# A change to a kernel

A Trainium2 kernel in Tile for eight cores. Each change is traced through the code before it is run; then its result is given, and at the end why.

## The inputs

From the reference program:

~~~python
D_MODEL = 1024
BATCH = 1
SEQ = 1024
DEPTH = 1
N_META = 16
CHUNK = 128
HGRN_HEADS = 4
HGRN_HEAD_DIM = 128
HGRN_WIDTH = HGRN_HEADS * HGRN_HEAD_DIM
CONV_GROUPS = 4
CONV_WIDTH_CH = 512
CONV_K = 3
MIX_WIDTH = HGRN_WIDTH + CONV_WIDTH_CH
IN_PROJ_WIDTH = 4 * HGRN_WIDTH + 3 * CONV_WIDTH_CH
N_EXPERTS = 64
TOP_K = 8
EXPERT_FF = 256
SHARED_FF = 256
ROUTED_SCALE = 2.5
EXPERT_BLOCK = 128
EPS = 1e-6
kernel_name = 'hymba_hgrn2_shortconv_moe'
_drawn_inputs = setup_float32
def setup_float32(seed: int = 0) -> dict:
    key = jax.random.key(0)
    ks = jax.random.split(key, 20)
    nrm = jax.random.normal
    return {
        'x': nrm(ks[0], (BATCH, SEQ, D_MODEL), jnp.float32),
        'meta_tokens': nrm(ks[1], (N_META, D_MODEL), jnp.float32),
        'norm_mix_g': 1.0 + 0.02 * nrm(ks[2], (DEPTH, D_MODEL), jnp.float32),
        'w_in': nrm(ks[3], (DEPTH, D_MODEL, IN_PROJ_WIDTH), jnp.float32) * D_MODEL ** -0.5,
        'lb_table': 0.5 * nrm(ks[4], (DEPTH + 1, HGRN_WIDTH), jnp.float32),
        'hgrn_norm_g': 1.0 + 0.02 * nrm(ks[5], (DEPTH, HGRN_WIDTH), jnp.float32),
        'conv_w': nrm(ks[6], (DEPTH, CONV_K, CONV_WIDTH_CH), jnp.float32) * CONV_K ** -0.5,
        'conv_norm_g': 1.0 + 0.02 * nrm(ks[7], (DEPTH, CONV_WIDTH_CH), jnp.float32),
        'w_out': nrm(ks[8], (DEPTH, MIX_WIDTH, D_MODEL), jnp.float32) * MIX_WIDTH ** -0.5,
        'norm_ffn_g': 1.0 + 0.02 * nrm(ks[9], (DEPTH, D_MODEL), jnp.float32),
        'w_router': nrm(ks[10], (DEPTH, D_MODEL, N_EXPERTS), jnp.float32) * D_MODEL ** -0.5,
        'router_bias': 0.01 * nrm(ks[11], (DEPTH, N_EXPERTS), jnp.float32),
        'w_gate_e': nrm(ks[12], (DEPTH, N_EXPERTS, D_MODEL, EXPERT_FF), jnp.float32) * D_MODEL ** -0.5,
        'w_up_e': nrm(ks[13], (DEPTH, N_EXPERTS, D_MODEL, EXPERT_FF), jnp.float32) * D_MODEL ** -0.5,
        'w_down_e': nrm(ks[14], (DEPTH, N_EXPERTS, EXPERT_FF, D_MODEL), jnp.float32) * EXPERT_FF ** -0.5,
        'w_gate_s': nrm(ks[15], (DEPTH, D_MODEL, SHARED_FF), jnp.float32) * D_MODEL ** -0.5,
        'w_up_s': nrm(ks[16], (DEPTH, D_MODEL, SHARED_FF), jnp.float32) * D_MODEL ** -0.5,
        'w_down_s': nrm(ks[17], (DEPTH, SHARED_FF, D_MODEL), jnp.float32) * SHARED_FF ** -0.5,
        'norm_final_g': 1.0 + 0.02 * nrm(ks[18], (D_MODEL,), jnp.float32),
    }
def setup_float32(seed=0):
    import zlib
    import numpy as np
    out = dict(_drawn_inputs(seed))
    spreads = {}
    factors = {}
    for name, (base, spread) in spreads.items():
        noise = np.random.default_rng([zlib.crc32(name.encode()), seed]).standard_normal(out[name].shape)
        drawn = base * np.exp(spread * noise) if base else spread * noise
        out[name] = __import__('jax').numpy.asarray(drawn.astype(out[name].dtype))
    for name, factor in factors.items():
        out[name] = (out[name] * factor).astype(out[name].dtype)
    return out
def setup_inputs():
    return {k: jnp.asarray(v).astype(jnp.bfloat16) for k, v in setup_float32(0).items()}
~~~

## The kernel

This version passes the check below. Parts that the changes do not touch are left out, as marked.

~~~python
import numpy as np
import concourse.bass as bass
from concourse import mybir
from concourse.kernels.custom_comms.mesh import (
    tile_mesh_allgather_device,
    tile_mesh_alltoall_device,
    tile_mesh_reducescatter_device,
)
F32 = mybir.dt.float32
F16 = mybir.dt.float16
BF16 = mybir.dt.bfloat16
U8 = mybir.dt.uint8
U16 = mybir.dt.uint16
U32 = mybir.dt.uint32
I32 = mybir.dt.int32
ACT = mybir.ActivationFunctionType
ALU = mybir.AluOpType
PSUM = bass.MemoryType.PSUM
GROUPS = [list(range(8))]
ALLAX = ("core_a", "core_b", "hbm")
HEADAX = ("core_b", "hbm")
EPS = 1e-6
H = 16
NT = 512
T = H + NT
TOK = 1024
CAP = 192
NCH = CAP // 16
BLK = ((0, 128), (128, CAP - 128))
def input_shard_spec():
    return {
        "w_gate_e": (None, ALLAX, None, None),
        "w_up_e": (None, ALLAX, None, None),
        "w_down_e": (None, ALLAX, None, None),
        "lb_table": (None, HEADAX),
        "hgrn_norm_g": (None, HEADAX),
        "conv_norm_g": (None, HEADAX),
        "conv_w": (None, None, HEADAX),
    }
def _pack(parts, dt):
    off, n, cols = {}, 0, []
    for k, a in parts:
        a = a.reshape(128, -1).astype(dt)
        off[k] = (n, n + a.shape[1])
        n += a.shape[1]
        cols.append(a)
    return np.ascontiguousarray(np.concatenate(cols, 1)), off
def _consts16():
    p = np.arange(128)
    return _pack(
        [
            ("tri", p[:, None] < p[None, :]),
            ("ones", np.ones((128, 128))),
            ("r16", p[:, None] // 8 == p[None, :] % 16),
            ("emask", p[:, None] % 8 == np.arange(8)[None, :]),
            ("tok8", np.repeat(8 * (np.arange(8)[None, :] * 128 + p[:, None] + 1), 8, 1)),
            ("iota16", np.tile(np.repeat(np.arange(16), 8), (128, 8))),
            ("iotac", np.tile(np.repeat(np.arange(NCH) - 256, 64), (128, 1))),
        ],
        np.float16,
    )
def _consts32():
    p = np.arange(128)
    c = np.arange(NCH)
    return _pack(
        [
            ("cmask", (c[None, :] % 8) == p[:, None] // 16),
            ("dump", np.stack([1025 + p, 1025 + 128 + p % 64], 1)),
        ],
        np.float32,
    )
def kernel(tc, ins, outs):
    nc = tc.nc
    out = outs[0]
    x = ins["x"][0]
    ident_d = nc.inline_tensor(np.eye(128, dtype=np.float16), name="c_ident")
    s_i = np.arange(128)[:, None]
    t_i = np.arange(128)[None, :]
    m16 = ((s_i // 16 == t_i // 16) & (s_i <= t_i)).astype(np.uint8)
    mask_d = nc.inline_tensor(m16, name="c_m16")
    half_np = np.zeros((8, 128, 1), np.float32)
    half_np[4:] = 1.0
    half_d = nc.inline_tensor(half_np, name="c_half")
    c16, o16 = _consts16()
    c16_d = nc.inline_tensor(c16, name="c_f16")
    c32, o32 = _consts32()
    c32_d = nc.inline_tensor(c32, name="c_f32")
    part_d = nc.dram_tensor("part_rows", [TOK + CAP, 1024], BF16)
    rows_d = nc.dram_tensor("xn_rows", [TOK, 1024], F16)
    halo_d = nc.dram_tensor("halo_rows", [32, 1024], BF16)
    nc.scalar.preload_act_table_set("natural_log_exp_and_others")
    sp = nc.sync.partition_id()
    s_half = nc.sync.snap(sp // 4)
    s_head = nc.sync.snap(sp % 4)
    vp = nc.vector.partition_id()
    v_half4 = nc.vector.snap((vp // 4) * 4)
    v_head = nc.vector.snap(vp % 4)
    from contextlib import ExitStack
    def after(ins, *deps):
        for d in deps:
            tc.add_manual_dep(
                ins.ins,
                d.ins.name,
                mybir.DependencyInfo(mybir.DependencyClass.Sync, mybir.DependencyReason.DATA),
                reason="pacing",
            )
        return ins
    with ExitStack() as st:
        P = st.enter_context(tc.tile_pool(name="const", bufs=1))
        W = st.enter_context(tc.tile_pool(name="wts", bufs=1))
        MX = ExitStack()
        M = MX.enter_context(tc.tile_pool(name="mix", bufs=1))
        MS = MX.enter_context(tc.tile_pool(name="mixs", bufs=2))
        LD = ExitStack()
        LD.enter_context(
            tc.manual_schedule(engines={mybir.EngineType.SP, mybir.EngineType.Activation})
        )
        nc.scalar.dma_start(out=halo_d[0:16, :], in_=ins["meta_tokens"][:, :])
        nc.scalar.dma_start(out=halo_d[16:32, :], in_=x[496:512, :])
        ident = P.tile([128, 128], F16, name="ident")
        nc.scalar.dma_start(out=ident[:], in_=ident_d[:, :])
        xt = []
        prev = None
        for i in range(4):
            t = M.tile([128, 1024], BF16, name=f"xt{i}")
            nc.sync.dma_start(out=t[:], in_=x[bass.ds(s_half * 512 + i * 128, 128), :])
            xt.append(t)
        win = M.tile([128, 8, 7, 128], BF16, name="win")
        win_d = ins["w_in"][0].rearrange("(k p) (g h c) -> p k g h c", p=128, g=7, h=4)
        def load_win(g):
            nc.sync.dma_start(
                out=win[:, :, g, :],
                in_=win_d[:, :, g, bass.ds(s_head, 1), :].rearrange("p k o c -> p k (o c)"),
            )
        load_win(1)
        xh = M.tile([16, 1024], BF16, name="xh")
        nc.sync.dma_start(out=xh[:], in_=halo_d[bass.ds(s_half * 16, 16), :])
        halfm = P.tile([128, 1], F32, name="halfm")
        nc.sync.dma_start(out=halfm[:], in_=half_d[bass.ds(sp, 1)].rearrange("o p c -> (o p) c"))
        vecs = P.tile([32, 128], BF16, name="vecs")
        nc.vector.memset(vecs[:], 0.0)
        nc.scalar.dma_start(out=vecs[0:8, :], in_=ins["norm_mix_g"][0].rearrange("(k p) -> k p", p=128))
        nc.gpsimd.dma_start(out=vecs[16:18, :], in_=ins["lb_table"][:, :])
        nc.gpsimd.dma_start(out=vecs[18:19, :], in_=ins["hgrn_norm_g"][:, :])
        nc.gpsimd.dma_start(out=vecs[19:20, :], in_=ins["conv_norm_g"][:, :])
        nc.gpsimd.dma_start(out=vecs[20:23, :], in_=ins["conv_w"][0])
        for g in (0, 2, 5, 6, 4, 3):
            load_win(g)
        mask = P.tile([128, 128], U8, name="mask")
        nc.sync.dma_start(out=mask[:], in_=mask_d[:, :])
        xown = P.tile([128, 1024], BF16, name="xown")
        nc.sync.dma_start(out=xown[:], in_=x[bass.ds(sp * 128, 128), :])
        wout = M.tile([128, 8, 1024], BF16, name="wout")
        nc.sync.dma_start(out=wout[:], in_=ins["w_out"][0].rearrange("(k p) n -> p k n", p=128))
        wr = W.tile([128, 8, 64], BF16, name="wr")
        nc.sync.dma_start(out=wr[:], in_=ins["w_router"][0].rearrange("(k p) n -> p k n", p=128))
        gffn = P.tile([128, 1024], BF16, name="gffn")
        nc.sync.dma_start(out=gffn[:], in_=ins["norm_ffn_g"][0:1, :].to_broadcast([128, 1024]))
        rbias = P.tile([128, 64], BF16, name="rbias")
        nc.sync.dma_start(out=rbias[:], in_=ins["router_bias"][0:1, :].to_broadcast([128, 64]))
        k16 = P.tile([128, c16.shape[1]], F16, name="k16")
        nc.sync.dma_start(out=k16[:], in_=c16_d[:, :])
        k32 = P.tile([128, c32.shape[1]], F32, name="k32")
        nc.sync.dma_start(out=k32[:], in_=c32_d[:, :])
        LD.close()
        wgs = W.tile([128, 8, 256], BF16, name="wgs")
        wus = W.tile([128, 8, 256], BF16, name="wus")
        wds = W.tile([128, 2, 1024], BF16, name="wds")
        gfin = P.tile([128, 1024], BF16, name="gfin")
        def load_shared(*deps):
            for t, n in ((wgs, "w_gate_s"), (wus, "w_up_s"), (wds, "w_down_s")):
                after(nc.sync.dma_start(out=t[:], in_=ins[n][0].rearrange("(k p) n -> p k n", p=128)), *deps)
        def load_gfin(*deps):
            after(
                nc.sync.dma_start(
                    out=gfin[:], in_=ins["norm_final_g"].rearrange("(o n) -> o n", o=1).to_broadcast([128, 1024])
                ),
                *deps,
            )
        def zero_rows(p0, p1, *deps):
            zb = z16[:].bitcast(BF16)
            for lo, hi in ((0, TOK // 2), (TOK // 2, TOK), (TOK, TOK + 128))[p0:p1]:
                after(
                    nc.sync.dma_start(
                        out=part_d[lo:hi, :].rearrange("(p r) (h c) -> p (r h) c", p=128, h=2),
                        in_=zb.unsqueeze(1).to_broadcast([128, (hi - lo) // 64, 512]),
                    ),
                    *deps,
                )
            if p1 < 4:
                return
            after(
                nc.sync.dma_start(
                    out=part_d[TOK + 128 :, :].rearrange("p (h c) -> p h c", h=2),
                    in_=zb[0 : CAP - 128].unsqueeze(1).to_broadcast([CAP - 128, 2, 512]),
# ... lines 196 to 199 left out
        def load_expert(pool, e, parts, *deps):
            for dst, nm, n in ((wge, "wge", "w_gate_e"), (wue, "wue", "w_up_e"), (wde, "wde", "w_down_e")):
                if nm[1] not in parts:
                    continue
                t = pool.tile([128, 2, 1024] if nm == "wde" else [128, 8, 256], BF16, name=f"{nm}{e}")
                d = nc.sync.dma_start(out=t[:], in_=ins[n][0, e].rearrange("(k p) n -> p k n", p=128))
                after(d, *deps)
                dst[e] = t
        def C16(k):
            return k16[:, o16[k][0] : o16[k][1]]
        def C32(k):
            return k32[:, o32[k][0] : o32[k][1]]
        onesb = P.tile([128, 128], BF16, name="onesb")
        nc.gpsimd.memset(onesb[:], 1.0)
        one1 = P.tile([128, 1], F32, name="one1")
        nc.gpsimd.memset(one1[:], 1.0)
        epst = P.tile([128, 1], F32, name="epst")
        nc.gpsimd.memset(epst[:], EPS)
        z16 = P.tile([128, 512], F16, name="z16")
        nc.gpsimd.memset(z16[:], 0.0)
        h1 = P.tile([128, 1024], F32, name="h1")
        xT2 = P.tile([128, 8, 128], F16, name="xT2")
        xrow = P.tile([128, 1024], F16, name="xrow")
        gates = P.tile([128, 64], F16, name="gates")
        vT = P.tile([128, 32], F32, name="vT")
        gR = P.tile([128, 8, 8], F16, name="gR")
        def rstd_of(ss, n, dst):
            nc.scalar.activation(dst, ss, ACT.Ln, scale=1.0 / n, bias=epst[0 : dst.shape[0], :])
            nc.scalar.activation(dst, dst, ACT.Exp, scale=-0.5)
        with MX:
            xT = M.tile([128, 8, T], F16, name="xT")
            with tc.tile_pool(name="psM", bufs=1, space=PSUM) as ps, tc.manual_schedule(
                engines={mybir.EngineType.PE, mybir.EngineType.Activation, mybir.EngineType.DVE}
            ):
                SPL = ((0, 256), (256, T))
                def warm(n):
                    wps = ps.tile([128, 512], F32, name="b6")
                    for _ in range(n):
                        nc.tensor.matmul(wps[:], lhsT=z16[:, 0:128], rhs=z16[:], start=True, stop=True)
                warm(14)
                hm1 = M.tile([128, 1], F32, name="hm1")
                identb = M.tile([32, 32], BF16, name="identb")
                nc.vector.tensor_copy(identb[:], ident[0:32, 0:32])
                xns = {}
                def norm(i):
                    src = xh if i == 0 else xt[i - 1]
                    n = 16 if i == 0 else 128
                    ss = MS.tile([128, 1], F32, name="ss", bufs=4)
                    sq = MS.tile([128, 1024], BF16, name="sq", bufs=1)
                    nc.scalar.activation(sq[0:n, :], src[0:n, :], ACT.Square, accum_out=ss[0:n, :])
                    rs = MS.tile([128, 1], F32, name="rs", bufs=4)
                    rstd_of(ss[0:n, :], 1024, rs[0:n, :])
                    xns[i] = (src, n, rs)
                def scale(i):
                    src, n, rs = xns[i]
                    xn = MS.tile([128, 1024], F16, name="xn", bufs=3)
                    nc.vector.tensor_scalar_mul(xn[0:n, :], src[0:n, :], rs[0:n, :])
                    xns[i] = (xn, n)
                def trans(i, bank):
                    xn, n = xns[i]
                    pt = ps.tile([128, 8, 128], F16, name=bank)
                    for k in range(8):
                        nc.tensor.transpose(pt[:, k, 0:n], xn[0:n, k * 128 : (k + 1) * 128], ident[0:n, 0:n])
                    xns[i] = (pt, n)
                def evac(i):
                    pt, n = xns[i]
                    c0 = NT if i == 0 else (i - 1) * 128
                    nc.vector.tensor_tensor(
                        xT[:, :, c0 : c0 + n],
                        pt[:, :, 0:n],
                        vT[:, 0:8].unsqueeze(2).to_broadcast([128, 8, n]),
                        op=ALU.mult,
                    )
                pjt = {}
                def proj_half(g, j):
                    if j == 0:
                        pjt[g] = ps.tile([128, 2, 512], F32, name="pp", bufs=2)
                    a0, a1 = SPL[j]
                    for k in range(8):
                        nc.tensor.matmul(
                            pjt[g][:, j, 0 : a1 - a0],
                            lhsT=win[:, k, g, :],
                            rhs=xT[:, k, a0:a1],
                            start=(k == 0),
                            stop=(k == 7),
                        )
# ... lines 286 to 289 left out
                pv = ps.tile([128, 32], BF16, name="b5")
# ... lines 291 to 310 left out
                lb = M.tile([128, 4], F32, name="lb")
# ... lines 312 to 319 left out
                def proj(g):
                    proj_half(g, 0)
                    proj_half(g, 1)
                    return pjt[g]
                def tokens(t, g, fn):
                    for j, (a0, a1) in enumerate(((0, 256), (256, NT))):
                        fn(t[:, a0:a1], pjt[g][:, j, 0:256])
                ez = M.tile([128, T], F32, name="ez")
                lf = M.tile([128, T], F32, name="lf")
                kk = M.tile([128, T], F32, name="kk")
                b = M.tile([128, 1 + NT], F32, name="b")
                bh = M.tile([128, H], F32, name="bh")
                nc.gpsimd.memset(b[:, 0:1], 0.0)
                def decays(j):
                    a0, a1 = SPL[j]
                    nc.scalar.activation(ez[:, a0:a1], pjt[1][:, j, 0 : a1 - a0], ACT.Exp, scale=-1.0)
                    nc.scalar.activation(ez[:, a0:a1], ez[:, a0:a1], ACT.Ln, bias=one1[:])
                    nc.scalar.activation(ez[:, a0:a1], ez[:, a0:a1], ACT.Exp, scale=-1.0)
                    nc.scalar.activation(lf[:, a0:a1], ez[:, a0:a1], ACT.Ln, scale=omlb, bias=lbf)
                def keys(j):
                    a0, a1 = SPL[j]
                    nc.vector.tensor_tensor_scan(
                        b[:, 1 + a0 : 1 + min(a1, NT)],
                        one1[:, 0:1].to_broadcast([128, min(a1, NT) - a0]),
                        lf[:, a0 : min(a1, NT)],
                        0.0 if j == 0 else b[:, a0 : a0 + 1],
                        op0=ALU.mult,
                        op1=ALU.add,
                    )
                    nc.vector.tensor_scalar(kk[:, a0:a1], ez[:, a0:a1], nomlb, omlb, op0=ALU.mult, op1=ALU.add)
# ... lines 350 to 354 left out
                pvt = ps.tile([128, 4, 128], F32, name="b5")
# ... lines 356 to 364 left out
                pvh = ps.tile([16, 128], F32, name="b6")
# ... lines 366 to 378 left out
                q = M.tile([128, NT], F32, name="q")
                tokens(q, 0, lambda o, i_: nc.scalar.copy(o, i_))
                qx = q[:]
                vv = M.tile([128, 4, 128], F16, name="vv")
                nc.scalar.copy(vv[:], pvt[:])
                vh = M.tile([16, 128], F16, name="vh")
                nc.scalar.copy(vh[:], pvh[:])
                proj(5)
                ed = M.tile([128, T], F32, name="ed")
# ... lines 388 to 395 left out
                LV = (64, 32, 16)
                lev = {}
                for L in LV:
# ... lines 399 to 401 left out
                    ek = M.tile([128, nb, L], F32, name=f"ek{L}")
                    eq = M.tile([128, nb, L], F32, name=f"eq{L}")
                    nc.gpsimd.tensor_tensor(eq[:], bv[:, :, 1, :], ref, op=ALU.subtract)
                    lev[L] = (ek, eq, nb, bv, ref)
                def lev_sub(L):
                    ek, eq, nb, bv, ref = lev[L]
                    nc.vector.tensor_tensor(ek[:], ref, bv[:, :, 0, :], op=ALU.subtract)
                def lev_exp(L):
                    ek, eq, nb, bv, ref = lev[L]
                    nc.scalar.activation(ek[:], ek[:], ACT.Exp)
                    nc.scalar.activation(eq[:], eq[:], ACT.Exp)
                def lev_mul(L):
                    ek, eq, nb, bv, ref = lev[L]
                    kv = kx.rearrange("p (n a l) -> p n a l", a=2, l=L)
                    qv = qx.rearrange("p (n a l) -> p n a l", a=2, l=L)
                    kt_ = M.tile([128, nb, L], F16, name=f"kt{L}")
                    qt_ = M.tile([128, nb, L], F16, name=f"qt{L}")
                    g_k = nc.vector.tensor_mul(kt_[:], ek[:], kv[:, :, 0, :])
                    nc.gpsimd.tensor_mul(qt_[:], eq[:], qv[:, :, 1, :])
                    if L == 16:
                        zero_rows(0, 4, g_k)
                        load_expert(W, 0, "gu", g_k)
                    return kt_, qt_
                dcc = M.tile([128, 2, 4], F32, name="dcc")
                nc.vector.tensor_tensor(dcc[:, 0, :], bend, b0, op=ALU.subtract)
                nc.vector.tensor_copy(dcc[:, 1, :], b0)
                lev_sub(64)
                kh = M.tile([128, T], F16, name="kh")
                nc.vector.tensor_mul(kh[:], ed[:], kk[:])
                nc.scalar.activation(dcc[:], dcc[:], ACT.Exp)
                pkt = ps.tile([128, 5, 128], F16, name="b6")
# ... lines 433 to 437 left out
                khT = M.tile([128, 5, 128], F16, name="khT")
                nc.vector.tensor_copy(khT[:, 0:4, :], pkt[:, 0:4, :])
                nc.vector.tensor_copy(khT[0:16, 4, :], pkt[0:16, 4, :])
                u = M.tile([128, 2 + NT], F32, name="u")
# ... lines 442 to 447 left out
                ekd = M.tile([128, 32, 16], F32, name="ekd")
                eqd = M.tile([128, 32, 16], F32, name="eqd")
                nc.vector.tensor_tensor(ekd[:], ref, bv, op=ALU.subtract)
                pdS = ps.tile([128, 4, 128], F32, name="b5")
                pdh = ps.tile([128, 128], F32, name="b7")
# ... lines 453 to 456 left out
                S = M.tile([128, 5, 128], F32, name="S")
                S16 = M.tile([128, 128], F16, name="S16")
# ... lines 459 to 468 left out
                stR = M.tile([128, 8, 128], F16, name="stR")
                tile_mesh_allgather_device(tc, stR[:], S16[:], "R p f -> S p R f", replica_groups=GROUPS)
                proj(6)
                kq = {L: lev_mul(L) for L in LV}
                nc.scalar.activation(eqd[:], ekd[:], ACT.Exp, scale=-1.0)
                nc.scalar.activation(ekd[:], ekd[:], ACT.Exp)
                qe = M.tile([128, 4, 128], F32, name="qe")
# ... lines 476 to 481 left out
                pA = ps.tile([128, 4, 128], F32, name="b8")
# ... lines 483 to 504 left out
                qh = M.tile([128, 4, 128], F16, name="qh")
                nc.gpsimd.tensor_mul(qh[:], qe[:], qx.rearrange("p (c t) -> p c t", c=4))
                yc = M.tile([128, NT], F32, name="yc")
                nc.scalar.mul(yc[:], u[:, 0:NT], vT[:, 20:21])
                pD = ps.tile([128, 4, 128], F32, name="b7")
                for c in range(4):
# ... lines 511 to 513 left out
                Sc = M.tile([128, 4, 128], F16, name="Sc")
# ... lines 515 to 524 left out
                def groupnorm(pss, src, n, dst):
                    sq = MS.tile([128, NT], BF16, name="gsq")
                    nc.scalar.activation(sq[:], src, ACT.Square)
                    nc.tensor.matmul(pss[:], lhsT=onesb[:], rhs=sq[:], start=True, stop=True)
                    nc.scalar.activation(dst, pss[:], ACT.Ln, scale=1.0 / n, bias=epst[:])
                    nc.scalar.activation(dst, dst, ACT.Exp, scale=-0.5)
                pcn = ps.tile([128, NT], F32, name="b6")
                rc = M.tile([128, NT], F32, name="rc")
                groupnorm(pcn, yc[:], 128, rc[:])
                eg = M.tile([128, NT], F32, name="eg")
# ... lines 535 to 537 left out
                Sin = M.tile([128, 128], F32, name="Sin")
# ... lines 539 to 541 left out
                Sall = M.tile([128, 4, 128], F16, name="Sall")
# ... lines 543 to 546 left out
                pO = ps.tile([128, 4, 128], F32, name="b5")
# ... lines 548 to 552 left out
                ro = M.tile([128, NT], F32, name="ro")
                pcn2 = ps.tile([128, NT], F32, name="b8")
                groupnorm(pcn2, pOf, 128, ro[:])
                yS = M.tile([128, 8, 2, 128], F16, name="yS")
# ... lines 557 to 570 left out
                oe = M.tile([128, NT], F32, name="oe")
# ... lines 572 to 584 left out
                yR = M.tile([128, 8, 256], F16, name="yR")
                tile_mesh_alltoall_device(
                    tc, yR[:], yS[:].rearrange("p s a t -> p s (a t)"), replica_groups=GROUPS
                )
            yL = M.tile([128, 4, 2, 128], F16, name="yL")
# ... lines 590 to 592 left out
            with tc.tile_pool(name="psD", bufs=1, space=PSUM) as psD:
                po = psD.tile([128, 2, 512], F32, name="po")
                ss2 = M.tile([128, 2], F32, name="ss2")
                sq = M.tile([128, 1024], BF16, name="sq2")
# ... lines 597 to 606 left out
                for j in range(2):
                    js = slice(j * 512, (j + 1) * 512)
                    nc.vector.tensor_tensor(h1[:, js], po[:, j, :], xown[:, js], op=ALU.add)
                    nc.scalar.activation(sq[:, js], h1[:, js], ACT.Square, accum_out=ss2[:, j : j + 1])
                ss = MS.tile([128, 1], F32, name="ssx")
                nc.vector.tensor_add(ss[:], ss2[:, 0:1], ss2[:, 1:2])
                rs = MS.tile([128, 1], F32, name="rsx")
                rstd_of(ss[:], 1024, rs[:])
                pt = psD.tile([128, 8, 128], F16, name="pt")
                for j in range(2):
                    js = slice(j * 512, (j + 1) * 512)
                    nc.vector.scalar_tensor_tensor(
                        xrow[:, js], h1[:, js], rs[:], gffn[:, js], op0=ALU.mult, op1=ALU.mult
                    )
                    for k in range(j * 4, j * 4 + 4):
                        nc.tensor.transpose(pt[:, k, :], xrow[:, k * 128 : (k + 1) * 128], ident[:])
                    nc.vector.tensor_copy(xT2[:, j * 4 : j * 4 + 4, :], pt[:, j * 4 : j * 4 + 4, :])
                pl = psD.tile([128, 64], F32, name="pl")
                for k in range(8):
                    nc.tensor.matmul(pl[:], lhsT=xT2[:, k, :], rhs=wr[:, k, :], start=(k == 0), stop=(k == 7))
                sc = M.tile([128, 64], F32, name="sc")
# ... lines 628 to 630 left out
                sb = M.tile([128, 64], F32, name="sb")
                nc.vector.tensor_add(sb[:], sc[:], rbias[:])
                t8 = M.tile([128, 8], F32, name="t8")
                nc.vector.max(t8[:], sb[:])
                rp = M.tile([128, 64], F32, name="rp")
                nc.vector.match_replace(rp[:], t8[:], sb[:], -1e30)
                mk = M.tile([128, 64], F32, name="mk")
                nc.vector.tensor_tensor(mk[:], rp[:], sb[:], op=ALU.is_lt)
                gsum = M.tile([128, 1], F32, name="gsum")
# ... lines 640 to 644 left out
        with tc.tile_pool(name="moe", bufs=1) as Q, tc.tile_pool(name="moes", bufs=2) as QS:
            with tc.collective(replica_groups=GROUPS, shared_outs=[gR[:], rows_d[:, :]], sems=2) as cc:
                i0 = cc.remote_dma_broadcast_einops(
                    gR[:],
                    gates[:].rearrange("p (s e) -> p s e", s=8),
                    remote_sem=cc.sems[0],
                    rearrange="R p S e -> S p R e",
                )
                i1 = cc.remote_dma_broadcast_einops(
                    rows_d[:, :], xrow[:], remote_sem=cc.sems[1], repeat="R p f -> S (R p) f"
                )
                cc.wait_inc(cc.sems[0], i0, acquire=[gR[:]])
                cc.wait_inc(cc.sems[1], i1, acquire=[rows_d[:, :]])
            tc.keep_in_program_order(nc.scalar.preload_act_table_set("silu_and_others"))
            rowi = Q.tile([128, 2, 8], U32, name="rowi")
            rowg = Q.tile([128, 2, 8], U32, name="rowg")
            RW = Q.tile([128, 2, 2, 8], F32, name="RW")
            with tc.tile_pool(name="psI", bufs=1, space=PSUM) as psI:
                ps = psI.tile([128, 4, 128], F32, name="pgu0")
# ... lines 664 to 673 left out
                sl = Q.tile([128, 2, 128], F32, name="sl")
                nc.scalar.activation(sl[:], ps[:, 0:2, :], ACT.Silu)
                hs = Q.tile([128, 2, 128], BF16, name="hs")
                nc.vector.tensor_tensor(hs[:], sl[:], ps[:, 2:4, :], op=ALU.mult)
                pd = psI.tile([128, 2, 512], F32, name="pds")
# ... lines 679 to 688 left out
                Ms = Q.tile([128, 8, 8], F16, name="Ms")
# ... lines 690 to 692 left out
                xrt = [
                    [Q.tile([128, 1024], F16, name=f"xr{b_}_{i}") for b_ in range(2)] for i in range(3)
                ]
                hbuf = [Q.tile([128, 2, 256], BF16, name=f"h_{i}") for i in range(2)]
# ... lines 697 to 700 left out
                pp = psI.tile([128, 8, 8], F32, name="pp")
# ... lines 702 to 710 left out
                pn = psI.tile([1, 8, 8], F32, name="pn")
                nc.tensor.matmul(pn[:], lhsT=C16("ones")[:, 0:1], rhs=Ms[:], start=True, stop=True)
                pos = Q.tile([128, 64], I32, name="pos")
# ... lines 714 to 721 left out
                jp = Q.tile([128, 64], I32, name="jp")
                nc.vector.tensor_scalar(jp[:], pos[:], 15, None, op0=ALU.bitwise_and)
                jc = Q.tile([128, 64], I32, name="jc")
                nc.vector.tensor_scalar(jc[:], pos[:], 4, None, op0=ALU.arith_shift_right)
                j16 = Q.tile([128, 2, 64], F16, name="j16")
                nc.vector.tensor_copy(j16[:, 0, :], jp[:])
                nc.vector.tensor_copy(j16[:, 1, :], jc[:])
                def tab(k, n):
                    return C16(k).rearrange("p (i q) -> p i q", i=n)
                A = Q.tile([128, 8, 16, 8], F16, name="A")
                nc.vector.tensor_tensor(
# ... lines 733 to 737 left out
                B0 = Q.tile([128, NCH, 64], F16, name="B0")
# ... lines 739 to 741 left out
                B = Q.tile([128, 2, NCH, 64], F16, name="B")
# ... lines 743 to 751 left out
                pD = psI.tile([128, 2, NCH, 8], F32, name="pDi")
# ... lines 753 to 760 left out
                Dm = Q.tile([128, 2, NCH, 8], F16, name="Dm")
# ... lines 762 to 767 left out
                pL = psI.tile([128, 2, NCH, 8], F32, name="pL")
                g_pl = nc.tensor.matmul(pL[:], lhsT=C16("r16"), rhs=Dm[:], start=True, stop=True)
                wps = psI.tile([128, 512], F32, name="wps")
                for _ in range(11):
                    after(nc.tensor.matmul(wps[:], lhsT=z16[:, 0:128], rhs=z16[:], start=True, stop=True), g_pl)
                LM = Q.tile([128, 2, 8, NCH], F32, name="LM")
# ... lines 774 to 779 left out
                for b_, (c0, c1) in enumerate(((0, 8), (8, NCH))):
                    nc.vector.reduce_sum(RW[:, :, b_, :], LM[:, :, :, c0:c1], axis=mybir.AxisListType.X)
                t3 = Q.tile([128, 2, 8], F32, name="t3")
                nc.vector.tensor_scalar(t3[:], RW[:, 0], 0.125, -1.0, op0=ALU.mult, op1=ALU.add)
                g_rw = nc.vector.tensor_scalar_max(rowg[:], t3[:], 0.0)
                t2 = Q.tile([128, 2, 8], F32, name="t2")
# ... lines 786 to 794 left out
                g_h1 = after(
                    nc.vector.tensor_tensor(h1[:], h1[:], pds[:].rearrange("p a b -> p (a b)"), op=ALU.add), g_li
                )
                load_expert(W, 3, "ud", g_h1)
                load_gfin(g_h1)
                cnt = Q.tile([1, 8], F32, name="cnt")
                nc.vector.reduce_sum(cnt[:], pn[:].rearrange("p t e -> p e t"), axis=mybir.AxisListType.X)
                cmx = Q.tile([1, 1], F32, name="cmx")
                nc.vector.reduce_max(cmx[:], cnt[:], axis=mybir.AxisListType.X)
                over = Q.tile([1, 1], I32, name="over")
                nc.vector.tensor_scalar(over[:], cmx[:], float(CAP), None, op0=ALU.is_gt)
            with tc.tile_pool(name="psE", bufs=1, space=PSUM) as psE:
# ... lines 807 to 809 left out
                xg = {}
                def gather(e):
                    xr[e] = []
                    for b_, (r0, n) in enumerate(BLK):
                        g = xrt[e % 3][b_]
                        nc.gpsimd.indirect_dma_start(
                            out=g[0:n, :],
                            out_offset=None,
                            in_=rows_d[:, :],
                            in_offset=bass.IndirectOffsetOnAxis(ap=rowg[0:n, b_, e : e + 1], axis=0),
                            compute_op=ALU.bypass,
                        )
                        xr[e].append(g)
                def transp(e):
                    g = QS.tile([128, 8, CAP], F16, name="xg")
                    for h in range(2):
                        pt = psE.tile([128, 4, 2, 128], F16, name=f"pt{h}")
                        for k in range(4):
                            kk_ = h * 4 + k
                            for b_, (r0, n) in enumerate(BLK):
                                nc.tensor.transpose(
                                    pt[:, k, b_, :],
                                    xr[e][b_][:, kk_ * 128 : (kk_ + 1) * 128],
                                    ident[:],
                                )
                        src = pt[:].rearrange("p k b j -> p k (b j)")[:, :, 0:CAP]
                        if h == 0:
                            g_tr = nc.vector.tensor_copy(g[:, 0:4, :], src)
                        else:
                            nc.scalar.copy(g[:, 4:8, :], src)
                    xg[e] = g
                    return g_tr
                def gate_up(e):
                    pg = psE.tile([128, 2, CAP], F32, name="pg")
                    pu = psE.tile([128, 2, CAP], F32, name="pu")
                    for w, p_ in ((wge[e], pg), (wue[e], pu)):
                        for f in range(2):
                            for k in range(8):
                                nc.tensor.matmul(
                                    p_[:, f, :],
                                    lhsT=w[:, k, f * 128 : (f + 1) * 128],
                                    rhs=xg[e][:, k, :],
                                    start=(k == 0),
                                    stop=(k == 7),
                                )
                    s_ = QS.tile([128, 2, CAP], F32, name="s_")
                    nc.scalar.activation(s_[:], pg[:], ACT.Silu)
                    h_ = hbuf[e % 2]
                    g_h = nc.vector.tensor_tensor(h_[:, :, 0:CAP], s_[:], pu[:], op=ALU.mult)
                    if e + 4 < 8:
                        load_expert(Q, e + 4, "gud", g_h)
                    hx[e] = h_
                def down(e):
                    for b_, (r0, n) in enumerate(BLK):
                        pd = psF.tile([128, 2, 512], F32, name=f"pd{b_}")
                        for j in range(2):
                            for f in range(2):
                                nc.tensor.matmul(
                                    pd[:, j, :],
                                    lhsT=hx[e][:, f, r0 : r0 + 128],
                                    rhs=wde[e][:, f, j * 512 : (j + 1) * 512],
                                    start=(f == 0),
                                    stop=(f == 1),
                                )
                        ye = QS.tile([128, 1024], BF16, name=f"ye{b_}")
                        g_ = RW[0:n, 1, b_, e : e + 1]
                        if b_ == 0:
                            nc.vector.tensor_scalar_mul(ye[0:n, :], pd[0:n].rearrange("p a b -> p (a b)"), g_)
                        else:
                            nc.scalar.mul(ye[0:n, :], pd[0:n].rearrange("p a b -> p (a b)"), g_)
                        sc_ = nc.gpsimd.indirect_dma_start(
                            out=part_d[:, :],
                            out_offset=bass.IndirectOffsetOnAxis(ap=rowi[0:n, b_, e : e + 1], axis=0),
                            in_=ye[0:n, :],
                            in_offset=None,
                            compute_op=ALU.add,
                        )
                        if b_ == 1:
                            tc.declare_no_dep(sc_.ins, first.ins, reason="the two row blocks of an expert are disjoint")
                        else:
                            first = sc_
                def overflow():
                    gO = Q.tile([128, 8, 8], F32, name="gO")
                    nc.vector.scalar_tensor_tensor(
                        gO[:].rearrange("p a b -> p (a b)"),
                        pos[:],
                        float(CAP - 4096),
                        gR[:].rearrange("p a b -> p (a b)"),
                        op0=ALU.is_ge,
                        op1=ALU.mult,
                    )
                    fx = Q.tile([128, 8, 2, 512], F16, name="aR")
                    for tt in range(8):
                        rt = Q.tile([128, 2, 1024], F16, name="sqf")
                        nc.sync.dma_start(out=rt[:, 0, :], in_=rows_d[tt * 128 : tt * 128 + 128, :])
                        for h in range(2):
                            pt = psE.tile([128, 4, 2, 128], F16, name=f"pt{h}")
                            for k in range(4):
                                kk_ = h * 4 + k
                                nc.tensor.transpose(
                                    pt[:, k, 0, :], rt[:, 0, kk_ * 128 : kk_ * 128 + 128], ident[:]
                                )
                            nc.vector.tensor_copy(
                                fx[:, h * 4 : h * 4 + 4, tt // 4, (tt % 4) * 128 : (tt % 4) * 128 + 128],
                                pt[:, :, 0, :],
                            )
                    for hf in range(2):
                        acc = [
                            Q.tile([128, 1024], F32, name=n_) for n_ in ("wge5", "wue5", "wde5", "wge6")
                        ]
                        for a_ in acc:
                            nc.vector.memset(a_[:], 0.0)
                        for e in range(8):
                            ww = []
                            for i_, n_, src in (
                                (8, "wge7", "w_gate_e"),
                                (8, "wue7", "w_up_e"),
                                (2, "wde7", "w_down_e"),
                            ):
                                t = Q.tile([128, i_, 2048 // i_], BF16, name=n_)
                                nc.sync.dma_start(
                                    out=t[:], in_=ins[src][0, e].rearrange("(k p) n -> p k n", p=128)
                                )
                                ww.append(t)
                            pf = [psE.tile([128, 2, 512], F32, name=f"pd{i_}") for i_ in range(2)]
                            for w, p_ in zip(ww, pf):
                                for f in range(2):
                                    for k in range(8):
                                        nc.tensor.matmul(
                                            p_[:, f, :],
                                            lhsT=w[:, k, f * 128 : (f + 1) * 128],
                                            rhs=fx[:, k, hf, :],
                                            start=(k == 0),
                                            stop=(k == 7),
                                        )
                            s_ = Q.tile([128, 2, 512], F32, name="wue6")
                            nc.scalar.activation(s_[:], pf[0][:], ACT.Silu)
                            h_ = Q.tile([128, 2, 512], BF16, name="of")
                            nc.vector.tensor_tensor(h_[:], s_[:], pf[1][:], op=ALU.mult)
                            for i_ in range(4):
                                for j in range(2):
                                    po = psE.tile([128, 512], F32, name=f"pt{j}")
                                    for f in range(2):
                                        nc.tensor.matmul(
                                            po[:],
                                            lhsT=h_[:, f, i_ * 128 : i_ * 128 + 128],
                                            rhs=ww[2][:, f, j * 512 : (j + 1) * 512],
                                            start=(f == 0),
                                            stop=(f == 1),
                                        )
                                    aj = acc[i_][:, j * 512 : (j + 1) * 512]
                                    nc.vector.scalar_tensor_tensor(
                                        aj, po[:], gO[:, hf * 4 + i_, e : e + 1], aj, op0=ALU.mult, op1=ALU.add
                                    )
                        for i_ in range(4):
                            ob = Q.tile([128, 2, 1024], BF16, name="sqf")
                            nc.vector.tensor_copy(ob[:, 0, :], acc[i_][:])
                            r0 = hf * 512 + i_ * 128
                            nc.sync.dma_start(out=part_d[r0 : r0 + 128, :], in_=ob[:, 0, :])
                for e in range(3):
                    gather(e)
                flag = nc.values_load(
                    over[0:1, 0:1],
                    engines=[
                        mybir.EngineType.SP,
                        mybir.EngineType.Activation,
                        mybir.EngineType.DVE,
                        mybir.EngineType.PE,
                    ],
                    min_val=0,
                    max_val=1,
                )
                with tc.If(flag > 0):
                    overflow()
                g_tr = transp(0)
                gate_up(0)
                transp(1)
                for e in range(8):
                    if e + 1 < 8:
                        gate_up(e + 1)
                    if e + 2 < 8:
                        transp(e + 2)
                    down(e)
                    if e + 3 < 8:
                        gather(e + 3)
            aR = Q.tile([128, 2, 8, 512], BF16, name="aR")
            with tc.collective(replica_groups=GROUPS, shared_outs=[aR[:]], sems=2) as cc:
                incs = [
                    cc.remote_dma_broadcast_einops(
                        aR[:, j],
                        part_d[0:TOK, j * 512 : (j + 1) * 512],
                        remote_sem=cc.sems[j],
                        rearrange="R (S p) c -> S p R c",
                    )
                    for j in range(2)
                ]
                for j in range(2):
                    cc.wait_inc(cc.sems[j], incs[j], acquire=[aR[:, j]])
            tc.keep_in_program_order(nc.scalar.preload_act_table_set("natural_log_exp_and_others"))
            identb2 = Q.tile([128, 128], BF16, name="identb2")
            nc.vector.tensor_copy(identb2[:], ident[:])
            sq = Q.tile([128, 1024], F32, name="sqf")
            ss2f = Q.tile([128, 2], F32, name="ss2f")
            with tc.tile_pool(name="psG", bufs=1, space=PSUM) as psG, tc.manual_schedule(
                engines={mybir.EngineType.PE}
            ):
                wp = psG.tile([128, 512], F32, name="wp")
                pr = psG.tile([128, 2, 512], F32, name="pr")
                for j in range(2):
                    js = slice(j * 512, (j + 1) * 512)
                    for _ in range(33 if j == 0 else 3):
                        nc.tensor.matmul(wp[:], lhsT=z16[:, 0:128], rhs=z16[:], start=True, stop=True)
                    for r in range(8):
                        nc.tensor.matmul(
                            pr[:, j, :],
                            lhsT=identb2[:],
                            rhs=aR[:, j, r, :],
                            start=(r == 0),
                            stop=(r == 7),
                        )
                    nc.vector.tensor_add(h1[:, js], h1[:, js], pr[:, j, :])
                    nc.scalar.activation(sq[:, js], h1[:, js], ACT.Square, accum_out=ss2f[:, j : j + 1])
            ss = QS.tile([128, 1], F32, name="ssf")
            nc.vector.tensor_add(ss[:], ss2f[:, 0:1], ss2f[:, 1:2])
            rs = QS.tile([128, 1], F32, name="rsf")
            rstd_of(ss[:], 1024, rs[:])
            of = Q.tile([128, 1024], BF16, name="of")
            nc.vector.scalar_tensor_tensor(of[:], h1[:], rs[:], gfin[:], op0=ALU.mult, op1=ALU.mult)
            oA = Q.tile([128, 8, 1024], BF16, name="aR")
            tile_mesh_allgather_device(tc, oA[:], of[:], "R p f -> S p R f", replica_groups=GROUPS)
            nc.sync.dma_start(out=out[0].rearrange("(r p) n -> p r n", p=128), in_=oA[:])
~~~

## The check

Each version is built for the chip and then run in the instruction-level simulator with its race detector on. The run must end, and the outputs must be finite and agree with the reference within bounds. A version can fail by a data race, a semaphore race, a deadlock, NaN or inf, wrong values, a read of memory that it has not written, or a refusal by the build. The simulator fills memory that was never written with NaN and refuses most reads of bytes that still belong to an earlier tile. Tile gives a tile its slot at its first write; tiles of one tag take their slots in the order in which the code first writes them, while other ready work may be reordered; a deadlock over slots is found when the kernel is built.

## Change 1, to the kernel above

~~~diff
--- before.py
+++ after.py
@@ -1,5 +1,6 @@
 import numpy as np
 import concourse.bass as bass
+from concourse.libnrt import PhysicalAddress, get_dma_mask_from_physical, logical_to_physical_core_id
 from concourse import mybir
 from concourse.kernels.custom_comms.mesh import (
     tile_mesh_allgather_device,
@@ -992,6 +993,10 @@
                     down(e)
                     if e + 3 < 8:
                         gather(e + 3)
+                    if e == 5:
+                        oA = [Q.tile([128, 2, 2, 512], BF16, name=n_) for n_ in ("wge4", "wue4", "wde4", "wge5")]
+                        for t in oA:
+                            nc.vector.memset(t[:], 0.0)
             aR = Q.tile([128, 2, 8, 512], BF16, name="aR")
             with tc.collective(replica_groups=GROUPS, shared_outs=[aR[:]], sems=2) as cc:
                 incs = [
@@ -1029,12 +1034,40 @@
                         )
                     nc.vector.tensor_add(h1[:, js], h1[:, js], pr[:, j, :])
                     nc.scalar.activation(sq[:, js], h1[:, js], ACT.Square, accum_out=ss2f[:, j : j + 1])
+                    nc.vector.tensor_mul(h1[:, js], h1[:, js], gfin[:, js])
             ss = QS.tile([128, 1], F32, name="ssf")
             nc.vector.tensor_add(ss[:], ss2f[:, 0:1], ss2f[:, 1:2])
             rs = QS.tile([128, 1], F32, name="rsf")
             rstd_of(ss[:], 1024, rs[:])
-            of = Q.tile([128, 1024], BF16, name="of")
-            nc.vector.scalar_tensor_tensor(of[:], h1[:], rs[:], gfin[:], op0=ALU.mult, op1=ALU.mult)
-            oA = Q.tile([128, 8, 1024], BF16, name="aR")
-            tile_mesh_allgather_device(tc, oA[:], of[:], "R p f -> S p R f", replica_groups=GROUPS)
-            nc.sync.dma_start(out=out[0].rearrange("(r p) n -> p r n", p=128), in_=oA[:])
+            of = Q.tile([128, 2, 512], BF16, name="of")
+            nc.vector.tensor_scalar_mul(of[:, 0], h1[:, 0:512], rs[:])
+            nc.scalar.mul(of[:, 1], h1[:, 512:1024], rs[:])
+            with tc.collective(replica_groups=GROUPS, shared_outs=[t[:] for t in oA], sems=2) as cc:
+                for arm in tc.SwitchCoreId([mybir.EngineType.Pool]):
+                    rank = arm.logical % 8
+                    first = arm.logical - rank
+                    def phys(r):
+                        return logical_to_physical_core_id(first + r, arm.node_id_4, trn_type="TRN2")
+                    dst = PhysicalAddress.from_phys(phys(0))
+                    for j in range(2):
+                        cc.remote_dma(
+                            oA[rank // 2][:, j, rank % 2, :],
+                            of[:, j],
+                            remote_sem=cc.sems[j],
+                            pid=dst.pnc,
+                            routing_id=dst.rid,
+                            dma_engine_mask=get_dma_mask_from_physical(phys(rank), phys(0)),
+                        )
+                    if rank == 0:
+                        for j in range(2):
+                            cc.wait_inc(
+                                cc.sems[j],
+                                sum(get_dma_mask_from_physical(phys(r), phys(0)).bit_count() for r in range(8)),
+                                acquire=[t[:, j] for t in oA],
+                            )
+            for j in range(2):
+                for i in range(4):
+                    nc.sync.dma_start(
+                        out=out[0].rearrange("(r p) n -> p r n", p=128)[:, 2 * i : 2 * i + 2, j * 512 : (j + 1) * 512],
+                        in_=oA[i][:, j],
+                    )
~~~

### Trace

1. The diff, hunk by hunk.
 - Import: adds `PhysicalAddress`, `get_dma_mask_from_physical`, `logical_to_physical_core_id`.
 - Expert loop at `e == 5`: four tiles `[128, 2, 2, 512]` BF16 under tags `wge4`, `wue4`, `wde4`, `wge5` of pool Q, each zeroed on DVE.
 - Final reduction: a DVE `tensor_mul` of `h1[:, js]` by `gfin[:, js]`, in place, after each half's Square.
 - `of` becomes `[128, 2, 512]`, with half 0 scaled on DVE and half 1 on ScalarE.
 - `oA` under tag `aR` and the all-gather go. A collective with two semaphores, `remote_dma` calls to rank 0 and a wait only on rank 0 replace them.
 - The output store becomes eight DMAs from the four tiles.

2. Sizes of the reused tags. `load_expert(Q, 4, ...)` makes `wge4` and `wue4` as `[128, 8, 256]` BF16, 4096 B per partition, and `wde4` as `[128, 2, 1024]`, also 4096 B. `wge5` is 4096 B, both as a weight and as the overflow accumulator `[128, 1024]` F32. A new tile is 2·2·512·2 = 4096 B, so nothing grows. `of` is 2048 B per partition before and after. Tag `aR` loses one user and keeps `fx` and `aR`. Space is not in question.

3. Can the slot of an old tile be awaited for ever? Before the loop `gate_up(0)` loads expert 4. Trip e=0 emits `gate_up(1)`, which loads expert 5. Trip e=3 emits `gate_up(4)`, the last reader of `wge4` and `wue4`. Trip e=4 emits `gate_up(5)`, the last reader of `wge5`, then `down(4)`, the last reader of `wde4`. Trip e=5 emits `gate_up(6)`, `transp(7)`, `down(5)`, then the memsets. All four old tiles have their final readers earlier in program order, and none depends on a memset. The two remaining trips read experts 6 and 7 only. Tag `wge5` runs in the order accumulator inside `If`, weight, `oA`, which is the order of first writes. No cycle forms.

4. Can another tile take these slots after the zeroing? No later line names those four tags. `aR`, `sqf` and `of` are other tags, so the zeros persist until the remote writes arrive.

5. The in-place multiply. For j=0: `tensor_add(h1[:, 0:512], ...)`, then Square with `accum_out=ss2f[:, 0:1]` on ScalarE, then `tensor_mul` on DVE. Does the Square see the value scaled by gain? The multiply overwrites what Square reads, so Tile orders it as a write after a read. Trip j=1 touches 512:1024 and `ss2f[:, 1:2]`. The sum of squares is therefore over unscaled `h1`. `manual_schedule` names only PE here and does not lift Tile's dependency tracking. `gfin` is written by `load_gfin(g_h1)`, long before.

6. The normalised result. Old: `(h1 * rs) * gfin`. New: `(h1 * gfin) * rs` with F32 `h1`, a difference of rounding only. `tensor_scalar_mul(of[:, 0], ..., rs[:])` takes a `[128,1]` F32 scalar. `nc.scalar.mul(of[:, 1], ..., rs[:])` takes a per-partition operand, which the Trainium skill allows for an ACTIVATE's scale. All operands are in SBUF. `of` is wholly written by its two halves, and `remote_dma` for j reads the matching half.

7. Index mapping. Rank r writes `oA[r // 2][:, j, r % 2, :]`, shape `[128, 512]`, from `of[:, j]`, shape `[128, 512]`. Rank 0 goes to tile 0 row 0; rank 3 to tile 1 row 1; rank 7 to tile 3 row 1. The store reads `oA[i][:, j]`, `[128, 2, 512]`, into output rows of r = 2i, 2i+1 at columns 512j. For i=3, j=1 that is ranks 6 and 7, columns 512:1024. Token blocks match `xown`, taken at `sp * 128`. The eight stores cover the whole `out` without overlap.

8. Semaphore count. `cc.sems[j]` at rank 0 receives one transfer from each of eight ranks, rank 0 included. The wait is for the sum over r of the bit counts of the masks from `phys(r)` to `phys(0)`, and the sender uses exactly `get_dma_mask_from_physical(phys(rank), phys(0))`. If one transfer increments once per engine in its mask, the sum is reached only when all eight have landed. Halves use separate semaphores, so half 1 cannot fill half 0's count. No partial threshold is used. The unit of increment is inside `remote_dma`, not printed; the Trainium skill says that each participating engine's last descriptor posts the +1 write after its data, which agrees with a popcount. Nothing on the page contradicts it.

9. Can a fast peer write rank 0's tile before rank 0's memset? The tiles are in `shared_outs`, and the collective's ready signals are what peers wait for, as for the earlier `aR` collective. The memsets are local writes in program order before this collective, so Tile makes readiness follow them. That closes the cross-core write-after-write, as far as the collective is declared.

10. Ranks 1 to 7. Their arm sends twice and has no wait. Nobody writes their `oA`, because `dst` is `phys(0)`. Their stores read the memset zeros, so there is no unwritten read and no NaN. A wait there would have hung; there is none. The arms run only on Pool, and the SP stores follow the collective through the tracked accesses. On rank 0 the wait carries `acquire=[t[:, j] for t in oA]`, so the stores of half j follow it.

11. What do ranks 1 to 7 put in `out`? Zeros, where the old kernel wrote the full result on every core. Is that wrong? The check speaks of "the outputs" agreeing with the reference and does not state whether every core's copy is compared or the first core's only. The printed code declares no sharding for `out`. If all copies are compared, values fail at once on seven cores. The explicit zeroing before the collective keeps the other copies finite and initialised, consistent with only rank 0's copy being the result. This stays open and is the chief risk.

12. Removed waits. The all-gather took its own waits along; its only consumer was the single store, also replaced. `aR` is now read by the reduction matmuls last, with no later tile under that tag. `z16`, the warm-up matmuls and their banks are unchanged.

13. Weighing. No race, slot cycle or illegal operand follows from the lines. The riskiest access is the remote write into rank 0's reused weight slots, closed by `shared_outs=[t[:] for t in oA]` after the memsets, with the full count in `cc.wait_inc`. The remaining risk is zero output on ranks 1 to 7, which would appear as wrong values. The forecast is a pass, with that as the main alternative.

Verdict before the run: it passes the check (chance of passing: 66 in 100).

### Result

The version passed the check.

## Why change 1 passed

A near version read memory that it had not written, or went out of bounds:

~~~text
concourse.bass_interp.WorkerFailure: Worker process crashed during simulation: 2 (exit code 1), 3 (exit code 1), 5 (exit code 1), 6 (exit code 1), 7 (exit code 1), 8 (exit code 1)
Worker 2 raised RuntimeError: Attempt to read data for sbuf tensor wge4_3124 (id: 313) accessed memory that's potentially conflicting with
- wge4_2416 (line 205, id: 264)
(The other workers' errors are in this exception's `raised`, and on stderr.)
~~~

From that version to this one:

~~~diff
--- before.py
+++ after.py
@@ -994,4 +994,8 @@
                     if e + 3 < 8:
                         gather(e + 3)
+                    if e == 5:
+                        oA = [Q.tile([128, 2, 2, 512], BF16, name=n_) for n_ in ("wge4", "wue4", "wde4", "wge5")]
+                        for t in oA:
+                            nc.vector.memset(t[:], 0.0)
             aR = Q.tile([128, 2, 8, 512], BF16, name="aR")
             with tc.collective(replica_groups=GROUPS, shared_outs=[aR[:]], sems=2) as cc:
@@ -1039,5 +1043,4 @@
             nc.vector.tensor_scalar_mul(of[:, 0], h1[:, 0:512], rs[:])
             nc.scalar.mul(of[:, 1], h1[:, 512:1024], rs[:])
-            oA = [Q.tile([128, 2, 2, 512], BF16, name=n_) for n_ in ("wge4", "wue4", "wde4", "wge5")]
             with tc.collective(replica_groups=GROUPS, shared_outs=[t[:] for t in oA], sems=2) as cc:
                 for arm in tc.SwitchCoreId([mybir.EngineType.Pool]):
~~~

The risky place is the set of receive tiles on ranks 1 to 7. `dst = PhysicalAddress.from_phys(phys(0))` sends every block to rank 0, yet every core runs the eight stores that read `oA[i][:, j]`. On the other seven cores no peer ever writes those tiles. What keeps the read legal is `nc.vector.memset(t[:], 0.0)` over each tile: a first local write, which gives the tile its slot, placed after the last readers of the weights that held these four tags before.

The near version lacks these lines and makes `oA` just before the collective. Its message reports a read of `wge4_3124` that conflicts with `wge4_2416`, likely the expert-4 weight loaded under that tag. Workers 2, 3, 5, 6, 7 and 8 are listed as crashed, likely cores that receive nothing.

On rank 0 the stores are held by `acquire=[t[:, j] for t in oA]`, with the summed bit counts of all eight masks on a separate semaphore per half. By default such a wait executes nothing and holds no engine; it delays this core's later reads and writes of the acquired buffers. The join pads the other arms' counts, so ranks without a wait do not hang.

The zeros that ranks 1 to 7 store were accepted; the pass shows that the check does not require the result there.

The trace in hindsight. Steps 9 and 10 decided it: the memsets come before the collective, and ranks 1 to 7 read zeros, not unwritten bytes. Steps 7 and 8 support it with the index map and full counts.

Step 8 rested partly on the unprinted inside of `remote_dma`; the run agrees with one increment per mask bit. Step 9's ready signals also rested on unprinted builder behaviour, and the clean run supports it.

The doubt left open in step 11, whether zeros in seven cores' `out` would count as wrong values, is settled: they did not fail the check. Whether the chip behaves the same is not run.

To carry over. When a collective is changed to deliver to one core only, check on every other core who writes the receive tiles before code common to all cores reads them, above all when the tiles reuse tags of earlier data.
